# A change to a kernel

A Trainium2 kernel in Tile. Each change is traced through the code before it is run; then its result is given, and at the end why.

## The inputs

From the reference program:

~~~python
D_MODEL = 1024
BATCH = 1
SEQ = 256
DEPTH = 2
N_A_LAYERS = DEPTH // 2
N_B_LAYERS = DEPTH - N_A_LAYERS
CHUNK = 128
A_EXPAND = 2
A_WIDTH = A_EXPAND * D_MODEL
A_GROUPS = 16
A_GROUP_DIM = A_WIDTH // A_GROUPS
HEAD_DIM = 64
N_Q_HEADS = D_MODEL // HEAD_DIM
N_KV_HEADS = max(1, N_Q_HEADS // 8)
Q_PER_KV = N_Q_HEADS // N_KV_HEADS
B_WIDTH = N_Q_HEADS * HEAD_DIM
KV_WIDTH = N_KV_HEADS * HEAD_DIM
WINDOW = 128
ROPE_THETA = 10000.0
EPS = 1e-5
N_MIXERS = 2
N_RET_LAYERS = (DEPTH + 1) // 2
N_MLA_LAYERS = DEPTH // 2
DN_ALPHA = (2.0 * DEPTH) ** 0.25
DN_BETA = (8.0 * DEPTH) ** -0.25
LN_EPS = 1e-5
ROPE_BASE = 10000.0
RET_HEADS = 4
RET_DK = D_MODEL // RET_HEADS
RET_DV = 2 * RET_DK
RET_HK = RET_HEADS * RET_DK
RET_HV = RET_HEADS * RET_DV
RET_IN = 2 * RET_HK + 2 * RET_HV
RET_CHUNK = 128
MLA_HEADS = 8
MLA_NOPE = 128
MLA_ROPE = 64
MLA_VDIM = 128
MLA_Q_RANK = 384
MLA_KV_RANK = 256
MLA_IN = MLA_Q_RANK + MLA_KV_RANK + MLA_ROPE
MLA_QBLOCK = 128
PEER_HEADS = 8
def setup_inputs(seed=0):
    out = dict(first_inputs(seed))
    for name, value in second_inputs(seed + 1).items():
        if name != "x":
            out[name + "_2"] = value
    return out
def setup_inputs(seed=0):
    import zlib
    import numpy as np
    out = dict(_drawn_inputs(seed))
    spreads = {}
    factors = {'a_norm_g': 5.345,
     'a_ln_g': 8.0,
     'a_ln_b': 8.0,
     'a_bs': 8.0,
     'kv_norm_g': 8.0,
     'b_kv': 4.573,
     'b_norm_g': 8.0,
     'b_bq': 8.0,
     'b_sinks': 3.894,
     'ret_gn_g_2': 8.0,
     'ret_gn_b_2': 8.0,
     'mla_q_norm_2': 8.0,
     'mla_kv_norm_2': 8.0,
     'peer_u_2': 2.94}
    for name, (base, spread) in spreads.items():
        noise = np.random.default_rng([zlib.crc32(name.encode()), seed]).standard_normal(out[name].shape)
        drawn = base * np.exp(spread * noise) if base else spread * noise
        out[name] = __import__('jax').numpy.asarray(drawn.astype(out[name].dtype))
    for name, factor in factors.items():
        out[name] = (out[name] * factor).astype(out[name].dtype)
    return out
~~~

## The kernel

This version passes the check below.

~~~python
import math
from contextlib import ExitStack
import numpy as np
import concourse.bass as bass
import concourse.tile as tile
from concourse import mybir
from concourse._compat import with_exitstack
F32 = mybir.dt.float32
F32R = mybir.dt.float32r
F16 = mybir.dt.float16
I32 = mybir.dt.int32
U32 = mybir.dt.uint32
AF = mybir.ActivationFunctionType
ALU = mybir.AluOpType
AX = mybir.AxisListType
D = 1024
KB = 8
EPS = 1e-5
ALPHA = 4.0 ** 0.25
NEG = -3.0e38
NCAND = [16 // (a + 1) for a in range(16)]
NC50 = sum(NCAND)
AHEAD = 300
NSPLIT = 5
U1 = 16
U2 = 64
PASSES = ((0, 64, 64, 7), (64, 64, 62, 7))
NT = 8
GSCALE = 2.0 ** 15
class Net:
    def __init__(s, ctx, tc, aps):
        s.ctx, s.tc, s.nc, s.d = ctx, tc, tc.nc, aps
        nc = s.nc
        s.cp = ctx.enter_context(tc.tile_pool(name="consts", bufs=1))
        s.wps = [ctx.enter_context(tc.tile_pool(name="weights", bufs=2))]
        s.turn = 0
        tc.cur_priority += 2 * AHEAD
        s.sp = ctx.enter_context(tc.tile_pool(name="small", bufs=4))
        s.ps = ctx.enter_context(tc.tile_pool(name="psum", bufs=4, space=bass.MemoryType.PSUM))
        s.xh = s.cp.tile([128, KB, 256], F32R, name="xh")
        s.xl = s.cp.tile([128, KB, 256], F32R, name="xl")
        s.iota = s.cp.tile([128, 128], F32, name="iota")
        nc.gpsimd.iota(s.iota, pattern=[[1, 128]], base=0, channel_multiplier=0,
                       allow_small_or_imprecise_dtypes=True)
        s.ident = s.cp.tile([128, 128], F32, name="ident")
        nc.gpsimd.memset(s.ident, 1.0)
        nc.gpsimd.affine_select(s.ident, s.ident, pattern=[[1, 128]], compare_op=ALU.is_equal, fill=0.0,
                                base=0, channel_multiplier=-1)
        s.eps = s.cp.tile([128, 1], F32, name="eps")
        nc.vector.memset(s.eps, EPS)
        s.al = [s.cp.tile([128, 128], F32R, name=f"al{i}") for i in range(2)]
        with tc.tile_pool(name="pal", bufs=1) as p:
            al = p.tile([128, 128], F32, name="al")
            nc.vector.tensor_scalar(al, s.ident, ALPHA, None, op0=ALU.mult)
            s.split(s.al[0], s.al[1], al)
    def phase(s, es, name):
        s.wps.append(es.enter_context(s.tc.tile_pool(name="w" + name, bufs=2)))
        es.callback(s.wps.pop)
        return es.enter_context(s.tc.tile_pool(name=name, bufs=1))
    def mm(s, tag="mm"):
        p = s.ps.tile([128, 512], F32, name="mm", tag=tag, bufs=4)
        return p
    @staticmethod
    def weave(main, side):
        n = 0
        for j, f in enumerate(main):
            f()
            want = (j + 1) * len(side) // len(main)
            for g in side[n:want]:
                g()
            n = want
    def accs(s):
        return [[s.ps.tile([128, 512], F32, name="acc", tag="acc", bufs=4) for _ in range(2)]
                for _ in range(2)]
    def unit(s, ap, cut=512):
        nc, n = s.nc, ap.shape[-1]
        wp = s.wps[s.turn % len(s.wps)]
        s.turn += 1
        parts = []
        with s.tc.high_priority(AHEAD):
            w = wp.tile([128, 1024], F32, name="w", tag="w", bufs=3)
            nc.sync.dma_start(w[:, :n], ap)
            for c in range(0, n, cut):
                m = min(cut, n - c)
                wh = wp.tile([128, 512], F32R, name="wh", tag="wh", bufs=NSPLIT)
                wl = wp.tile([128, 512], F32R, name="wl", tag="wl", bufs=NSPLIT)
                s.split(wh[:, :m], wl[:, :m], w[:, c:c + m])
                parts.append((wh, wl))
        return [cut, parts]
    @staticmethod
    def cols(w, c0, n):
        cut, parts = w
        hi, lo = parts[c0 // cut]
        c = c0 % cut
        return hi[:, c:c + n], lo[:, c:c + n]
    def split(s, hi, lo, src):
        s.nc.scalar.copy(hi, src)
        s.nc.vector.tensor_tensor(lo, src, hi.bitcast(F32), op=ALU.subtract)
    def mm3(s, out, a, b, start, stop):
        s.nc.tensor.matmul(out, a[0], b[0], start=start, stop=False)
        s.nc.tensor.matmul(out, a[0], b[1], start=False, stop=False)
        s.nc.tensor.matmul(out, a[1], b[0], start=False, stop=stop)
    def bcast(s, pool, ap, n, name, **kw):
        t = pool.tile([128, n], F32, name=name, **kw)
        s.nc.sync.dma_start(t, bass.AP(tensor=ap.tensor, offset=ap.offset, ap=[[0, 128], [1, n]]))
        return t
    def transposes(s, src, n):
        p = s.mm()
        for j in range(n):
            s.nc.tensor.transpose(p[:, j * 128:(j + 1) * 128], src(j), s.ident)
        return p
    def split_t(s, src, xh, xl, nk=KB):
        for tt in range(2):
            s.split_rows(src(tt), tt, xh, xl, nk)
    def split_rows(s, row, tt, xh, xl, nk=KB):
        for k0 in range(0, nk, 4):
            n = min(4, nk - k0)
            p = s.transposes(lambda j: row[:, (k0 + j) * 128:(k0 + j) * 128 + 128], n)
            pv = p[:, :n * 128].rearrange("p (k t) -> p k t", t=128)
            s.split(xh[:, k0:k0 + n, tt * 128:(tt + 1) * 128],
                    xl[:, k0:k0 + n, tt * 128:(tt + 1) * 128], pv)
    def rstd_of(s, ss, scale):
        sd = s.sp.tile([128, 1], F32, name="sd")
        s.nc.scalar.activation(sd, ss, AF.Sqrt, bias=s.eps, scale=scale)
        r = s.sp.tile([128, 1], F32, name="rstd")
        s.nc.vector.reciprocal(r, sd)
        return r
    def rms(s, pool, x):
        trash = pool.tile([128, x.shape[-1]], F32, name="trash", tag="trash", bufs=1)
        ss = s.sp.tile([128, 1], F32, name="ss")
        s.nc.scalar.activation(trash, x, AF.Square, accum_out=ss)
        return s.rstd_of(ss, 1.0 / x.shape[-1])
    def aggregate(s, st):
        mv = s.sp.tile([128, 2], F32, name="bnmv")
        s.nc.vector.bn_aggr(mv, st)
        return mv[:, 0:1], s.rstd_of(mv[:, 1:2], 1.0)
    def moments(s, chunks):
        st = s.sp.tile([128, len(chunks), 6], F32, name="bnst")
        for i, c in enumerate(chunks):
            s.nc.vector.bn_stats(st[:, i, :], c)
        return s.aggregate(st)
    def o1(s, units, n_units, lhs, outs, n=512):
        per = 1024 // n
        nk = n_units * per
        for u in range(n_units):
            s.o1_unit(s.unit(units(u)), u, nk, lhs, outs, n)
    def o1_unit(s, w, u, nk, lhs, outs, n=512):
        per = 1024 // n
        for j in range(per):
            k = u * per + j
            for tt in range(2):
                sl = slice(tt * 128, tt * 128 + 128)
                s.mm3(outs[tt], (lhs[0][:, k, sl], lhs[1][:, k, sl]),
                      s.cols(w, j * n, n), k == 0, k == nk - 1)
    def o2(s, w, j0, nk, rhs, out):
        for k in range(nk):
            s.mm3(out, s.cols(w, (j0 + k) * 128, 128), (rhs[0][:, k, :], rhs[1][:, k, :]), k == 0, k == nk - 1)
    def out_unit(s, acc, w, y, first, last):
        for n in range(2):
            for tt in range(2):
                s.mm3(acc[tt][n], (y[0][:, tt * 128:tt * 128 + 128], y[1][:, tt * 128:tt * 128 + 128]),
                      s.cols(w, n * 512, 512), first, last)
    def rope(s, pool, dst, src, cos, sin, nh, half):
        nc = s.nc
        n = nh * half
        c = cos[:, None, :].to_broadcast([128, nh, half])
        si = sin[:, None, :].to_broadcast([128, nh, half])
        x1, x2 = src[:, :, :half], src[:, :, half:]
        t = [pool.tile([128, 512], F32, name=f"rp{i}", tag=f"rp{i}", bufs=1) for i in range(4)]
        t = [a[:, :n].rearrange("p (h d) -> p h d", d=half) for a in t]
        nc.vector.tensor_tensor(t[0], x1, c, op=ALU.mult)
        nc.vector.tensor_tensor(t[1], x2, si, op=ALU.mult)
        nc.vector.tensor_tensor(t[2], x2, c, op=ALU.mult)
        nc.vector.tensor_tensor(t[3], x1, si, op=ALU.mult)
        nc.vector.tensor_tensor(dst[:, :, :half], t[0], t[1], op=ALU.subtract)
        nc.vector.tensor_tensor(dst[:, :, half:], t[2], t[3], op=ALU.add)
    def skip_path(s, acc):
        for tt in range(2):
            sl = slice(tt * 128, tt * 128 + 128)
            for n in range(2):
                for j in range(4):
                    k = n * 4 + j
                    o = acc[tt][n][:, j * 128:j * 128 + 128]
                    s.nc.tensor.matmul(o, s.xh[:, k, sl], s.al[0], start=j == 0, stop=False)
                    s.nc.tensor.matmul(o, s.xh[:, k, sl], s.al[1], start=False, stop=False)
                    s.nc.tensor.matmul(o, s.xl[:, k, sl], s.al[0], start=False, stop=False)
    def post_ln(s, room, acc, g_ap, b_ap):
        nc = s.nc
        g, b = room[0], room[1]
        for t, ap in ((g, g_ap), (b, b_ap)):
            nc.sync.dma_start(t, bass.AP(tensor=ap.tensor, offset=ap.offset, ap=[[0, 128], [1, D]]))
        for tt in range(2):
            r = room[2 + tt]
            mu, rstd = s.moments(acc[tt])
            for n in range(2):
                c = slice(n * 512, n * 512 + 512)
                nc.vector.scalar_tensor_tensor(r[:, c], acc[tt][n], mu, g[:, c], op0=ALU.subtract, op1=ALU.mult)
                nc.vector.scalar_tensor_tensor(r[:, c], r[:, c], rstd, b[:, c], op0=ALU.mult, op1=ALU.add)
        return room[2:]
    def next_x(s, rows):
        s.split_t(lambda tt: rows[tt], s.xh, s.xl)
    def gmlp(s, h):
        s.h = h
        nc, d = s.nc, s.d
        with ExitStack() as es:
            p = s.phase(es, "pa")
            with s.tc.high_priority():
                for tt in range(2):
                    nc.sync.dma_start(s.h[:, tt, :], d["x"][tt * 128:tt * 128 + 128, :])
                g = s.bcast(p, d["a_norm_g"], D, "ang")
                xn = p.tile([128, 2, D], F32, name="xn")
                for tt in range(2):
                    r = s.rms(p, s.h[:, tt, :])
                    nc.vector.scalar_tensor_tensor(xn[:, tt, :], s.h[:, tt, :], r, g, op0=ALU.mult, op1=ALU.mult)
                s.next_x([xn[:, tt, :] for tt in range(2)])
            X = (s.xh, s.xl)
            v = p.tile([128, 2, 2048], F32, name="v")
            st = p.tile([128, 2, 4, 6], F32, name="vst")
            for c in range(4):
                outs = [s.mm(), s.mm()]
                s.o1(lambda u: d["a_v"][c * 4 + u], 4, X, outs)
                for tt in range(2):
                    nc.scalar.copy(v[:, tt, c * 512:(c + 1) * 512], outs[tt])
                    nc.vector.bn_stats(st[:, tt, c, :], outs[tt])
            lg = s.bcast(p, d["a_ln_g"], 2048, "lg")
            lb = s.bcast(p, d["a_ln_b"], 2048, "lb")
            bs = s.bcast(p, d["a_bs"], 2048, "bs")
            wsT = p.tile([128, 16, 128], F32, name="wsT")
            nc.sync.dma_start(wsT, d["a_wsT"].rearrange("s (g t) -> s g t", t=128))
            nc.gpsimd.affine_select(wsT, wsT, pattern=[[0, 16], [1, 128]], compare_op=ALU.is_ge,
                                    fill=0.0, base=0, channel_multiplier=-1)
            mv = [s.aggregate(st[:, tt]) for tt in range(2)]
            def norm_v(c):
                cc = slice(c * 512, c * 512 + 512)
                for tt in range(2):
                    vt = v[:, tt, cc]
                    nc.vector.scalar_tensor_tensor(vt, vt, mv[tt][0], lg[:, cc], op0=ALU.subtract, op1=ALU.mult)
                    nc.vector.scalar_tensor_tensor(vt, vt, mv[tt][1], lb[:, cc], op0=ALU.mult, op1=ALU.add)
            acc = s.accs()
            def gate(f):
                gp = s.mm()
                s.o2(s.unit(d["a_g"][f]), 0, KB, X, gp[:, :256])
                sg = p.tile([128, 256], F32, name="sg", bufs=2)
                nc.scalar.activation(sg, gp[:, :256], AF.Silu)
                up = s.mm()
                s.o2(s.unit(d["a_u"][f]), 0, KB, X, up[:, :256])
                ug = p.tile([128, 256], F32, name="ug", bufs=3)
                nc.vector.tensor_tensor(ug, up[:, :256], sg, op=ALU.mult)
                return ug
            ys = {}
            def mix(f, ug):
                sv = s.mm()
                for tt in range(2):
                    nc.tensor.matmul(sv[:, tt * 128:tt * 128 + 128], v[:, tt, f * 128:(f + 1) * 128],
                                     wsT[:, f, :], start=True, stop=True)
                y = p.tile([128, 2, 128], F32, name="y", bufs=2)
                nc.vector.tensor_tensor(y, sv[:, :256].rearrange("p (c t) -> p c t", t=128),
                                        bs[:, None, f * 128:(f + 1) * 128].to_broadcast([128, 2, 128]), op=ALU.add)
                y = y.rearrange("p c t -> p (c t)")
                nc.vector.tensor_tensor(y, y, ug, op=ALU.mult)
                yh = p.tile([128, 256], F32R, name="yh", bufs=3)
                yl = p.tile([128, 256], F32R, name="yl", bufs=3)
                s.split(yh, yl, y)
                ys[f] = (yh, yl)
            def out(f):
                s.out_unit(acc, s.unit(d["a_out"][f]), ys.pop(f), f == 0, f == 15)
            norm_v(0)
            ugs = {0: gate(0)}
            for f in range(16):
                if f + 1 < 16:
                    ugs[f + 1] = gate(f + 1)
                if f % 4 == 1 and f < 12:
                    norm_v(f // 4 + 1)
                mix(f, ugs.pop(f))
                if f:
                    out(f - 1)
            out(15)
            s.residual(acc)
    def residual(s, acc, *only):
        for tt in only or range(2):
            for n in range(2):
                hs = s.h[:, tt, n * 512:(n + 1) * 512]
                s.nc.vector.tensor_tensor(hs, hs, acc[tt][n], op=ALU.add)
    def swa(s):
        nc, d = s.nc, s.d
        with ExitStack() as es:
            p = s.phase(es, "pb")
            kg = s.bcast(p, d["kv_norm_g"], D, "kg")
            bg = s.bcast(p, d["b_norm_g"], D, "bg")
            fg = s.bcast(p, d["final_norm_g"], D, "fg")
            bkv = s.bcast(p, d["b_kv"], 256, "bkv")
            bq = s.bcast(p, d["b_bq"], D, "bq")
            sink = s.bcast(p, d["b_sinks"], 16, "sink")
            cs = p.tile([128, 2, 2, 32], F32, name="cs")
            nc.sync.dma_start(cs, d["swa_cs"].rearrange("p (a t f) -> p a t f", a=2, t=2))
            zero = p.tile([128, 512], F32, name="zero")
            nc.gpsimd.memset(zero, 0.0)
            mask = [p.tile([128, 512], F32, name=f"mask{i}") for i in range(2)]
            nc.gpsimd.affine_select(mask[0].rearrange("p (h j) -> p h j", j=128),
                                    zero.rearrange("p (h j) -> p h j", j=128),
                                    pattern=[[0, 4], [-1, 128]], compare_op=ALU.is_ge, fill=NEG, base=0,
                                    channel_multiplier=1)
            m1 = mask[1].rearrange("p (h c j) -> p h c j", h=2, c=2)
            z1 = zero.rearrange("p (h c j) -> p h c j", h=2, c=2)
            nc.gpsimd.affine_select(m1[:, :, 0, :], z1[:, :, 0, :], pattern=[[0, 2], [1, 128]],
                                    compare_op=ALU.is_gt, fill=NEG, base=0, channel_multiplier=-1)
            nc.gpsimd.affine_select(m1[:, :, 1, :], z1[:, :, 1, :], pattern=[[0, 2], [-1, 128]],
                                    compare_op=ALU.is_ge, fill=NEG, base=0, channel_multiplier=1)
            x2 = [p.tile([128, KB, 256], F32R, name=f"x2{i}", tag="xy", bufs=2) for i in range(2)]
            for tt in range(2):
                r = s.rms(p, s.h[:, tt, :])
                for gain, xh, xl in ((kg, x2[0], x2[1]), (bg, s.xh, s.xl)):
                    xk = p.tile([128, D], F32, name="xk", bufs=2)
                    nc.vector.scalar_tensor_tensor(xk, s.h[:, tt, :], r, gain, op0=ALU.mult, op1=ALU.mult)
                    s.split_rows(xk, tt, xh, xl)
            X = (s.xh, s.xl)
            kv = p.tile([128, 2, 256], F32, name="kv")
            kd = p.tile([128, 2, 2, 2, 64], F32, name="kd")
            outs = [s.mm("acc"), s.mm("acc")]
            s.o1(lambda u: d["b_kvw"][u], 2, x2, [o[:, :256] for o in outs], n=256)
            for tt in range(2):
                nc.vector.tensor_tensor(kv[:, tt, :], outs[tt][:, :256], bkv, op=ALU.add)
                s.rope(p, kd[:, tt, :, 0, :], kv[:, tt, :128].rearrange("p (h d) -> p h d", d=64),
                       cs[:, 0, tt, :], cs[:, 1, tt, :], 2, 32)
                nc.scalar.copy(kd[:, tt, :, 1, :], kd[:, tt, :, 0, :])
            kT = p.tile([128, 2, 256], F32, name="kT")
            tp = s.transposes(lambda j: kd[:, j % 2, j // 2].rearrange("p a d -> p (a d)"), 4)
            nc.scalar.copy(kT, tp.rearrange("p (h t) -> p h t", t=256))
            qT = p.tile([128, 8, 256], F32, name="qT")
            sinks = sink.rearrange("p (k j a) -> p k a j", k=2, a=2)
            PT = [p.tile([128, 1 + c, 2, 2, 4, 128], F32, name=f"PT{c}") for c in range(2)]
            def q_units(c):
                outs = [s.mm("acc"), s.mm("acc")]
                return outs, [lambda u=u: s.o1_unit(s.unit(d["b_q"][c * 4 + u]), u, KB, X, outs) for u in range(4)]
            def q_rope(c, outs):
                cc = slice(c * 512, c * 512 + 512)
                for tt in range(2):
                    q = p.tile([128, 512], F32, name="q", bufs=2)
                    nc.vector.tensor_tensor(q, outs[tt], bq[:, cc], op=ALU.add)
                    q3 = q.rearrange("p (h d) -> p h d", d=64)
                    s.rope(p, q3, q3, cs[:, 0, tt, :], cs[:, 1, tt, :], 8, 32)
                    tp = s.transposes(lambda j: q[:, j * 128:j * 128 + 128], 4)
                    nc.scalar.copy(qT[:, c * 4:c * 4 + 4, tt * 128:tt * 128 + 128],
                                   tp.rearrange("p (k t) -> p k t", t=128))
            def attend(ch, kvh, a, j0):
                nh, nk = (4, 1) if ch == 0 else (2, 2)
                sc = s.mm()
                b = a * 64
                for j in range(nh):
                    nc.tensor.matmul(sc[:, j * nk * 128:(j + 1) * nk * 128],
                                     qT[b:b + 64, kvh * 4 + j0 + j, ch * 128:ch * 128 + 128],
                                     kT[b:b + 64, kvh, 0:nk * 128], start=True, stop=True)
                sm = p.tile([128, 512], F32, name="sm", bufs=3)
                nc.vector.scalar_tensor_tensor(sm, sc, 0.125, mask[ch], op0=ALU.mult, op1=ALU.add)
                s3 = sm.rearrange("p (h k) -> p h k", h=nh)
                st = p.tile([128, 6, 4], F32, name="swst", bufs=3)
                mx, nm, den, es_ = (st[:, i, :nh] for i in range(4))
                sk = sinks[:, kvh, a, j0:j0 + nh]
                nc.vector.tensor_reduce(mx, s3, axis=AX.X, op=ALU.max)
                nc.vector.tensor_tensor(mx, mx, sk, op=ALU.max)
                nc.vector.tensor_scalar(nm, mx, -1.0, None, op0=ALU.mult)
                nc.vector.tensor_tensor(es_, sk, mx, op=ALU.subtract)
                nc.scalar.activation(es_, es_, AF.Exp)
                for j in range(nh):
                    nc.scalar.activation(s3[:, j, :], s3[:, j, :], AF.Exp, bias=nm[:, j:j + 1],
                                         accum_out=den[:, j:j + 1])
                nc.vector.tensor_tensor(den, den, es_, op=ALU.add)
                nc.vector.reciprocal(den, den)
                nc.vector.tensor_tensor(s3, s3, den[:, :, None].to_broadcast([128, nh, nk * 128]), op=ALU.mult)
                tp = s.transposes(lambda j: sm[:, j * 128:j * 128 + 128], 4)
                nc.scalar.copy(PT[ch][:, :, kvh, a, j0:j0 + nh, :], tp.rearrange("p (j c q) -> p c j q", c=nk, q=128))
            heads = lambda kvh: [lambda ch=ch, a=a, j0=j0: attend(ch, kvh, a, j0)
                                 for ch in range(2) for a in range(2) for j0 in range(0, 4, 4 - 2 * ch)]
            yh, yl = (p.tile([128, 8, 256], F32R, name=f"y{i}", tag="xy", bufs=2) for i in range(2))
            sg = p.tile([128, 8, 256], F32, name="sg")
            def g_unit(f):
                gp = s.mm("acc")
                s.o2(s.unit(d["b_g"][f]), 0, KB, X, gp[:, :256])
                nc.scalar.activation(sg[:, f, :], gp[:, :256], AF.Silu)
            def values(kvh, ch):
                o = s.mm()
                for a in range(2):
                    for c in range(1 + ch):
                        nc.tensor.matmul(o[a * 64:a * 64 + 64, :], kv[:, c, 128 + kvh * 64:192 + kvh * 64],
                                         PT[ch][:, c, kvh, a].rearrange("p j q -> p (j q)"),
                                         start=c == 0, stop=c == ch)
                bl, sl = slice(kvh * 4, kvh * 4 + 4), slice(ch * 128, ch * 128 + 128)
                y = sg[:, bl, sl]
                nc.vector.tensor_tensor(y, y, o.rearrange("p (j q) -> p j q", q=128), op=ALU.mult)
                s.split(yh[:, bl, sl], yl[:, bl, sl], y)
            o0, u0 = q_units(0)
            s.weave(u0, [])
            o1, u1 = q_units(1)
            q_rope(0, o0)
            s.weave(u1, heads(0)[:2])
            q_rope(1, o1)
            s.weave([lambda f=f: g_unit(f) for f in range(8)], heads(0)[2:] + heads(1))
            for kvh in range(2):
                for ch in range(2):
                    values(kvh, ch)
            acc = s.accs()
            for f in range(8):
                s.out_unit(acc, s.unit(d["b_out"][f]), (yh[:, f, :], yl[:, f, :]), f == 0, f == 7)
            for tt in range(2):
                s.residual(acc, tt)
                r = s.rms(p, s.h[:, tt, :])
                nc.vector.scalar_tensor_tensor(s.h[:, tt, :], s.h[:, tt, :], r, fg, op0=ALU.mult, op1=ALU.mult)
                s.split_rows(s.h[:, tt, :], tt, s.xh, s.xl)
    def tables(s, tp):
        nc, d = s.nc, s.d
        s.cos = tp.tile([128, 2, 128], F32, name="cos")
        s.sin = tp.tile([128, 2, 128], F32, name="sin")
        s.cs32 = s.cp.tile([128, 2, 2, 32], F32, name="cs32")
        with s.tc.tile_pool(name="ptab", bufs=1) as p:
            inv = s.bcast(p, d["inv_freq"], 128, "inv")
            pi = p.tile([128, 2], I32, name="pi")
            nc.sync.dma_start(pi, d["pos"])
            pf = p.tile([128, 2], F32, name="pf")
            nc.vector.tensor_copy(pf, pi)
            ang = p.tile([128, 2, 128], F32, name="ang")
            for tt in range(2):
                nc.vector.tensor_scalar(ang[:, tt, :], inv, pf[:, tt:tt + 1], None, op0=ALU.mult)
            n = p.tile([128, 2, 128], F32, name="n")
            ni = p.tile([128, 2, 128], I32, name="ni")
            nc.vector.tensor_scalar(n, ang, 1.0 / (2 * math.pi), None, op0=ALU.mult)
            nc.vector.tensor_copy(ni, n)
            nc.vector.tensor_copy(n, ni)
            c1 = 6.28125
            c2 = float(np.float32(np.round((2 * math.pi - c1) * 2 ** 21) / 2 ** 21))
            c3 = 2 * math.pi - c1 - c2
            f2 = lambda t: t.rearrange("p a f -> p (a f)")
            for c in (c1, c2, c3):
                nc.vector.scalar_tensor_tensor(f2(ang), f2(n), -c, f2(ang), op0=ALU.mult, op1=ALU.add)
            for op, c in ((ALU.is_gt, -2 * math.pi), (ALU.is_lt, 2 * math.pi)):
                lim = math.pi if op == ALU.is_gt else -math.pi
                nc.vector.tensor_scalar(n, ang, lim, c, op0=op, op1=ALU.mult)
                nc.vector.tensor_tensor(ang, ang, n, op=ALU.add)
            lim = 3.1415925
            nc.vector.tensor_scalar(ang, ang, lim, -lim, op0=ALU.min, op1=ALU.max)
            nc.scalar.activation(s.sin, ang, AF.Sin)
            nc.vector.tensor_scalar(n, ang, -1.0, None, op0=ALU.mult)
            nc.vector.tensor_tensor(n, n, ang, op=ALU.max)
            nc.vector.tensor_scalar(n, n, -1.0, math.pi / 2, op0=ALU.mult, op1=ALU.add)
            nc.scalar.activation(s.cos, n, AF.Sin)
            nc.vector.tensor_copy(s.cs32[:, 0], s.cos[:, :, 0:128:4])
            nc.vector.tensor_copy(s.cs32[:, 1], s.sin[:, :, 0:128:4])
    def retention(s):
        nc, d = s.nc, s.d
        with ExitStack() as es:
            p = s.phase(es, "pc")
            s.tables(p)
            l = s.bcast(p, d["decay"], 8, "l")
            y, w, m, q0 = (p.tile([128, 8], F32, name=f"lg{i}") for i in range(4))
            nc.scalar.activation(y, l, AF.Exp)
            nc.vector.tensor_scalar(w, y, -1.0, 1.0, op0=ALU.mult, op1=ALU.add)
            nc.scalar.activation(q0, w, AF.Ln)
            nc.vector.tensor_scalar(w, w, -1.0, None, op0=ALU.add)
            nc.vector.tensor_scalar(m, w, 0.0, None, op0=ALU.is_equal)
            nc.vector.tensor_tensor(w, w, m, op=ALU.add)
            nc.vector.reciprocal(w, w)
            nc.vector.tensor_tensor(q0, q0, w, op=ALU.mult)
            nc.vector.tensor_tensor(q0, q0, m, op=ALU.subtract)
            lgam = p.tile([128, 8], F32, name="lgam")
            nc.vector.scalar_tensor_tensor(lgam, q0, -1.0, y, op0=ALU.mult, op1=ALU.mult)
            nc.vector.tensor_scalar(m, m, -2.0, None, op0=ALU.mult)
            nc.vector.tensor_tensor(m, m, y, op=ALU.mult)
            nc.vector.tensor_tensor(lgam, lgam, m, op=ALU.add)
            dl = p.tile([128, 2, 256], F32, name="dl")
            nc.gpsimd.iota(dl, pattern=[[-128, 2], [1, 256]], base=0, channel_multiplier=-1,
                           allow_small_or_imprecise_dtypes=True)
            dp = p.tile([128, 512], F32, name="dp")
            dn = p.tile([128, 512], F32, name="dn")
            d2 = dl.rearrange("p a n -> p (a n)")
            nc.vector.tensor_scalar(dp, d2, 0.0, None, op0=ALU.max)
            nc.vector.tensor_scalar(dn, d2, -1.0, 0.0, op0=ALU.mult, op1=ALU.max)
            dec = p.tile([128, 4, 512], F32, name="dec")
            for h in range(4):
                nc.vector.tensor_scalar(d2, dn, lgam[:, 4 + h:5 + h], None, op0=ALU.mult)
                nc.vector.scalar_tensor_tensor(d2, dp, lgam[:, h:h + 1], d2, op0=ALU.mult, op1=ALU.add)
                nc.scalar.activation(dec[:, h, :], d2, AF.Exp)
            X = (s.xh, s.xl)
            qk = [p.tile([128, 8, 256], F32, name=f"qk{i}") for i in range(2)]
            for c in range(4):
                outs = [s.mm(), s.mm()]
                s.o1(lambda u: d["r_qk"][c * 4 + u], 4, X, outs)
                for tt in range(2):
                    ro = p.tile([128, 512], F32, name="ro", bufs=2)
                    r3 = ro.rearrange("p (h d) -> p h d", d=256)
                    s.rope(p, r3, outs[tt].rearrange("p (h d) -> p h d", d=256), s.cos[:, tt, :], s.sin[:, tt, :],
                           2, 128)
                    tp = s.transposes(lambda j: ro[:, j * 128:j * 128 + 128], 4)
                    nc.scalar.activation(qk[c // 2][:, (c % 2) * 4:(c % 2) * 4 + 4, tt * 128:tt * 128 + 128],
                                         tp.rearrange("p (k t) -> p k t", t=128), AF.Copy,
                                         scale=1.0 if c < 2 else 1.0 / 16)
            S = p.tile([128, 4, 2, 256], F32, name="S")
            for h in range(4):
                sc = s.mm()
                for mt in range(2):
                    for k in range(2):
                        nc.tensor.matmul(sc[:, mt * 256:mt * 256 + 256], qk[1][:, h * 2 + k, mt * 128:mt * 128 + 128],
                                         qk[0][:, h * 2 + k, :], start=k == 0, stop=k == 1)
                nc.vector.tensor_tensor(S[:, h].rearrange("p m n -> p (m n)"), sc, dec[:, h, :], op=ALU.mult)
            v = p.tile([128, 2, 4, 512], F32, name="v")
            yn = p.tile([128, 2, 4, 512], F32, name="yn")
            for h in range(4):
                outs = [s.mm(), s.mm()]
                s.o1(lambda u: d["r_v"][h * 4 + u], 4, X, outs)
                for tt in range(2):
                    nc.scalar.copy(v[:, tt, h, :], outs[tt])
                for nt in range(2):
                    yp = s.mm()
                    for mt in range(2):
                        nc.tensor.matmul(yp, S[:, h, mt, nt * 128:nt * 128 + 128], v[:, mt, h, :],
                                         start=mt == 0, stop=mt == 1)
                    mu, rstd = s.moments([yp])
                    nc.vector.tensor_scalar(yn[:, nt, h, :], yp, mu, rstd, op0=ALU.subtract, op1=ALU.mult)
            gng = p.tile([128, 16], F32, name="gng")
            gnb = p.tile([128, 16], F32, name="gnb")
            nc.sync.dma_start(gng, d["gn_g"])
            nc.sync.dma_start(gnb, d["gn_b"])
            acc = s.accs()
            s.skip_path(acc)
            ys = {}
            def gate(f):
                gp = s.mm()
                s.o2(s.unit(d["r_g"][f]), 0, KB, X, gp[:, :256])
                sg = p.tile([128, 256], F32, name="sg", bufs=2)
                nc.scalar.activation(sg, gp[:, :256], AF.Silu)
                tp = s.transposes(lambda j: yn[:, j, f // 4, (f % 4) * 128:(f % 4) * 128 + 128], 2)
                y = p.tile([128, 256], F32, name="y", bufs=2)
                nc.scalar.activation(y, tp[:, :256], AF.Identity, scale=gng[:, f:f + 1], bias=gnb[:, f:f + 1])
                nc.vector.tensor_tensor(y, y, sg, op=ALU.mult)
                yh = p.tile([128, 256], F32R, name="yh", bufs=4)
                yl = p.tile([128, 256], F32R, name="yl", bufs=4)
                s.split(yh, yl, y)
                ys[f] = (yh, yl)
            for f in range(18):
                if f < 16:
                    gate(f)
                if f > 1:
                    s.out_unit(acc, s.unit(d["r_out"][f - 2]), ys.pop(f - 2), False, f == 17)
            room = p.tile([128, 4, D], F32, name="room")
            s.next_x(s.post_ln([room[:, j, :] for j in range(4)], acc, d["ln_mix_g"][0], d["ln_mix_b"][0]))
    def mla(s):
        nc, d = s.nc, s.d
        with ExitStack() as es:
            p = s.phase(es, "pe")
            qg = s.bcast(p, d["mla_q_norm"], 384, "qg")
            kg = s.bcast(p, d["mla_kv_norm"], 256, "kg")
            cos, sin = s.cs32[:, 0], s.cs32[:, 1]
            acc = s.accs()
            for k in range(KB):
                w = s.unit(d["m_in"][k], 384)
                for tt in range(2):
                    sl = slice(tt * 128, tt * 128 + 128)
                    for n, (c0, c1) in enumerate(((0, 384), (384, 704))):
                        s.mm3(acc[tt][n][:, :c1 - c0], (s.xh[:, k, sl], s.xl[:, k, sl]),
                              s.cols(w, c0, c1 - c0), k == 0, k == KB - 1)
            cq = p.tile([128, 2, 384], F32, name="cq")
            ck = p.tile([128, 2, 256], F32, name="ck")
            kr = p.tile([128, 2, 2, 64], F32, name="kr")
            for tt in range(2):
                r = s.rms(p, acc[tt][0][:, :384])
                nc.vector.scalar_tensor_tensor(cq[:, tt, :], acc[tt][0][:, :384], r, qg, op0=ALU.mult, op1=ALU.mult)
                r = s.rms(p, acc[tt][1][:, :256])
                nc.vector.scalar_tensor_tensor(ck[:, tt, :], acc[tt][1][:, :256], r, kg, op0=ALU.mult, op1=ALU.mult)
                s.rope(p, kr[:, tt, 0:1, :], acc[tt][1][:, None, 256:320], cos[:, tt, :], sin[:, tt, :], 1, 32)
                nc.scalar.copy(kr[:, tt, 1, :], kr[:, tt, 0, :])
            cqT = [p.tile([128, 3, 256], F32R, name=f"cqT{i}") for i in range(2)]
            ckT = [p.tile([128, 2, 256], F32R, name=f"ckT{i}") for i in range(2)]
            s.split_t(lambda tt: cq[:, tt], cqT[0], cqT[1], 3)
            s.split_t(lambda tt: ck[:, tt], ckT[0], ckT[1], 2)
            krT = p.tile([128, 256], F32, name="krT")
            tp = s.transposes(lambda j: kr[:, j].rearrange("p a d -> p (a d)"), 2)
            nc.scalar.copy(krT, tp[:, :256])
            qnT = p.tile([128, 8, 256], F32, name="qnT")
            knT = p.tile([128, 8, 256], F32, name="knT")
            qrT = p.tile([128, 4, 256], F32, name="qrT")
            v = p.tile([128, 2, D], F32, name="v")
            outs = [s.mm(), s.mm()]
            k = 0
            for u in range(2):
                n = 2 if u == 0 else 1
                w = s.unit(d["m_uqr"][:, u * 1024:u * 1024 + n * 512])
                for j in range(n):
                    for tt in range(2):
                        sl = slice(tt * 128, tt * 128 + 128)
                        s.mm3(outs[tt], (cqT[0][:, k, sl], cqT[1][:, k, sl]),
                              s.cols(w, j * 512, 512), k == 0, k == 2)
                    k += 1
            for tt in range(2):
                ro = p.tile([128, 512], F32, name="ro", bufs=2)
                s.rope(p, ro.rearrange("p (h d) -> p h d", d=64), outs[tt].rearrange("p (h d) -> p h d", d=64),
                       cos[:, tt, :], sin[:, tt, :], 8, 32)
                tp = s.transposes(lambda j: ro[:, j * 128:j * 128 + 128], 4)
                nc.scalar.copy(qrT[:, :, tt * 128:tt * 128 + 128], tp.rearrange("p (k t) -> p k t", t=128))
            for u in range(4):
                w = s.unit(d["m_uqn"][u], 384)
                o = s.mm()
                for j in range(2):
                    s.o2(w, j * 3, 3, cqT, o[:, j * 256:j * 256 + 256])
                nc.scalar.copy(qnT[:, u * 2:u * 2 + 2, :], o.rearrange("p (h t) -> p h t", t=256))
            for u in range(2):
                w = s.unit(d["m_ukn"][u])
                for j0 in range(0, 4, 2):
                    o = s.mm()
                    for j in range(2):
                        s.o2(w, (j0 + j) * 2, 2, ckT, o[:, j * 256:j * 256 + 256])
                    nc.scalar.copy(knT[:, u * 4 + j0:u * 4 + j0 + 2, :], o.rearrange("p (h t) -> p h t", t=256))
            vp = s.accs()
            for k in range(2):
                w = s.unit(d["m_uv"][k])
                s.out_unit(vp, w, (ckT[0][:, k, :], ckT[1][:, k, :]), k == 0, k == 1)
            for tt in range(2):
                for n in range(2):
                    nc.scalar.copy(v[:, tt, n * 512:(n + 1) * 512], vp[tt][n])
            scale = 192.0 ** -0.5
            oh = p.tile([128, 8, 256], F32R, name="oh")
            ol = p.tile([128, 8, 256], F32R, name="ol")
            for h0 in range(0, 8, 2):
                PT = p.tile([128, 2, 2, 2, 128], F32, name="PT", bufs=2)
                for j in range(2):
                    hh = h0 + j
                    sc = s.mm()
                    for qt in range(2):
                        sl = slice(qt * 128, qt * 128 + 128)
                        o = sc[:, qt * 256:qt * 256 + 256]
                        nc.tensor.matmul(o, qnT[:, hh, sl], knT[:, hh, :], start=True, stop=False)
                        nc.tensor.matmul(o, qrT[j * 64:j * 64 + 64, hh // 2, sl], krT[j * 64:j * 64 + 64, :],
                                         start=False, stop=True)
                    st = p.tile([128, 2, 2], F32, name="mst", bufs=3)
                    nm, den = st[:, 0, :], st[:, 1, :]
                    nc.vector.tensor_reduce(nm, sc.rearrange("p (h k) -> p h k", h=2), axis=AX.X, op=ALU.max)
                    nc.vector.tensor_scalar(nm, nm, -scale, None, op0=ALU.mult)
                    P = p.tile([128, 2, 256], F32, name="P", bufs=3)
                    for qt in range(2):
                        nc.scalar.activation(P[:, qt, :], sc[:, qt * 256:qt * 256 + 256], AF.Exp, bias=nm[:, qt:qt + 1],
                                             scale=scale, accum_out=den[:, qt:qt + 1])
                    nc.vector.reciprocal(den, den)
                    nc.vector.tensor_tensor(P, P, den[:, :, None].to_broadcast([128, 2, 256]), op=ALU.mult)
                    tp = s.transposes(lambda i: P[:, i // 2, (i % 2) * 128:(i % 2) * 128 + 128], 4)
                    nc.scalar.copy(PT[:, j], tp.rearrange("p (a c q) -> p c a q", a=2, c=2))
                o = s.mm()
                for j in range(2):
                    hh = h0 + j
                    for c in range(2):
                        nc.tensor.matmul(o[:, j * 256:j * 256 + 256], v[:, c, hh * 128:hh * 128 + 128],
                                         PT[:, j, c].rearrange("p a q -> p (a q)"), start=c == 0, stop=c == 1)
                s.split(oh[:, h0:h0 + 2, :], ol[:, h0:h0 + 2, :], o.rearrange("p (h t) -> p h t", t=256))
            acc = s.accs()
            s.skip_path(acc)
            for f in range(8):
                s.out_unit(acc, s.unit(d["m_out"][f]), (oh[:, f, :], ol[:, f, :]), False, f == 7)
            room = p.tile([128, 4, D], F32, name="room")
            s.next_x(s.post_ln([room[:, j, :] for j in range(4)], acc, d["ln_mix_g"][1], d["ln_mix_b"][1]))
    def route(s, p, tt, s16, i16, tabs, scratch):
        nc = s.nc
        flat = scratch.rearrange("p b t -> p (b t)")
        take = lambda o, *shape: flat[:, o:o + math.prod(shape)].rearrange(
            *{2: ("p (a b) -> p a b",), 3: ("p (a b c) -> p a b c",)}[len(shape)],
            **dict(zip("abc", shape)))
        S4 = s16.rearrange("p (h c) k -> p h c k", c=2)
        I4 = i16.rearrange("p (h c) k -> p h c k", c=2)
        cse = take(0, 2, 8, NC50)
        cs, ce = cse[:, 0], cse[:, 1]
        rm = take(1024, 5, 128)
        e1, ts, pf, e = (rm[:, j, :].rearrange("p (h k) -> p h k", k=16) for j in range(4))
        e = rm[:, 3, :]
        pu = rm[:, 4, :].bitcast(U32).rearrange("p (h k) -> p h k", k=16)
        nc.vector.tensor_scalar(e1, I4[:, :, 0, :], 128.0, None, op0=ALU.mult)
        for dst, a1, a2 in ((cs, S4[:, :, 0, :], S4[:, :, 1, :]), (ce, e1, I4[:, :, 1, :])):
            o = 0
            for a in range(8):
                n = NCAND[a]
                nc.vector.tensor_tensor(dst[:, :, o:o + n], a1[:, :, a:a + 1].to_broadcast([128, 8, n]),
                                        a2[:, :, 0:n], op=ALU.add)
                o += n
            nc.vector.tensor_tensor(dst[:, :, o:], a1[:, :, 8:16], a2[:, :, 0:1].to_broadcast([128, 8, 8]),
                                    op=ALU.add)
        yield
        for h in range(8):
            s.top16(flat[:, 1728:1792], ts[:, h, :], pu[:, h, :], cs[:, h, :])
            yield
        nc.vector.tensor_copy(pf, pu)
        oh = take(1792, 16, NC50)
        for h in range(8):
            nc.vector.tensor_tensor(oh, s.iota[:, None, :NC50].to_broadcast([128, 16, NC50]),
                                    pf[:, h, :, None].to_broadcast([128, 16, NC50]), op=ALU.is_equal)
            nc.vector.tensor_tensor(oh, oh, ce[:, h, None, :].to_broadcast([128, 16, NC50]), op=ALU.mult)
            nc.vector.tensor_reduce(e[:, h * 16:h * 16 + 16], oh, axis=AX.X, op=ALU.add)
            yield
        gei = take(2688, 5, 128)
        ei, g = gei[:, 3:, :].bitcast(I32), gei[:, :3, :]
        nc.vector.tensor_copy(ei[:, 0, :], e)
        nc.vector.tensor_scalar(ei[:, 1, :], ei[:, 0, :], 127, None, op0=ALU.bitwise_and)
        nc.vector.tensor_scalar(ei[:, 0, :], ei[:, 0, :], 7, None, op0=ALU.logical_shift_right)
        nc.vector.tensor_copy(g[:, 0:2, :], ei)
        g3 = g[:, 2, :].rearrange("p (h k) -> p h k", k=16)
        nc.vector.tensor_tensor(g3, ts, ts[:, :, 0:1].to_broadcast([128, 8, 16]), op=ALU.subtract)
        nc.scalar.activation(g3, g3, AF.Exp)
        den = p.tile([128, 8], F32, name="den")
        nc.vector.tensor_reduce(den, g3, axis=AX.X, op=ALU.add)
        nc.vector.reciprocal(den, den)
        nc.vector.tensor_tensor(g3, g3, den[:, :, None].to_broadcast([128, 8, 16]), op=ALU.mult)
        tp = s.transposes(lambda j: g[:, j, :], 3)
        sl = slice(tt * 128, tt * 128 + 128)
        nc.vector.tensor_copy(tabs[0][:, sl], tp[:, :128])
        nc.vector.tensor_copy(tabs[1][:, sl], tp[:, 128:256])
        rest = rm[:, 4, :]
        nc.vector.tensor_scalar(rest, tp[:, 256:384], GSCALE, None, op0=ALU.mult)
        for j in range(2):
            part = tabs[2][:, j, sl]
            nc.vector.tensor_copy(part, rest)
            if j == 0:
                nc.vector.tensor_tensor(rest, rest, part, op=ALU.subtract)
    def top16(s, rest, vals, idx, src):
        nc = s.nc
        rest = rest[:, :src.shape[-1]]
        nc.vector.max(vals[:, 0:8], src)
        nc.vector.max_index(idx[:, 0:8], vals[:, 0:8], src)
        nc.vector.match_replace(rest, vals[:, 0:8], src, NEG)
        nc.vector.max(vals[:, 8:16], rest)
        nc.vector.max_index(idx[:, 8:16], vals[:, 8:16], rest)
    def peer(s, i):
        nc, d = s.nc, s.d
        with ExitStack() as es:
            pw = es.enter_context(s.tc.tile_pool(name=f"pw{i}", bufs=1))
            X = (s.xh, s.xl)
            hst = pw.tile([128, 128, 256], F32, name="hst")
            tabs = [pw.tile([128, 256], F32, name=f"tab{j}") for j in range(2)]
            tabs.append(pw.tile([128, 2, 256], F16, name="tabg"))
            p = pw
            si = hst[:, 116:120, :].rearrange("p (t a) (x k) -> p t a x k", a=2, k=16)
            rest = hst[:, 115, :]
            s16 = [si[:, t, 0] for t in range(2)]
            i16 = [si[:, t, 1].bitcast(U32) for t in range(2)]
            skv = hst[:, 120:, :].rearrange("p b t -> p (b t)")
            nc.sync.dma_start(skv, d[f"p_sk{i}"])
            def u_block(b):
                hp = s.mm("acc")
                s.o2(s.unit(d[f"p_u{i}"][b]), 0, KB, X, hp[:, :256])
                nc.scalar.activation(hst[:, b, :], hp[:, :256], AF.Gelu)
            def q_unit(c):
                sk = skv[:, c * 128:c * 128 + 128]
                qp = s.mm()
                s.o2(s.unit(d[f"p_q{i}"][c]), 0, KB, X, qp[:, :256])
                qT = p.tile([128, 256], F32, name="qT", tag="wd", bufs=4)
                nc.scalar.copy(qT, qp[:, :256])
                sc = s.mm()
                for tt in range(2):
                    o = sc[:, tt * 128:tt * 128 + 128]
                    nc.tensor.matmul(o, qT[:, tt * 128:tt * 128 + 128], sk, start=True, stop=True)
                ss = p.tile([128, 256], F32, name="ss", tag="wd", bufs=4)
                nc.scalar.copy(ss, sc[:, :256])
                for tt in range(2):
                    s.top16(rest[:, tt * 128:tt * 128 + 128], s16[tt][:, c, :], i16[tt][:, c, :],
                            ss[:, tt * 128:tt * 128 + 128])
            def v_block(b):
                wh = p.tile([128, 256], F32R, name="wdh", tag="wd", bufs=4)
                wl = p.tile([128, 256], F32R, name="wdl", tag="wd", bufs=4)
                s.split(wh, wl, hst[:, b, :])
                s.out_unit(acc, s.unit(d[f"p_v{i}"][b]), (wh, wl), False, b == 127)
            def gate(t0, b0, nb, act):
                gp = s.gates(p, t0, b0, nb, tabs, t0 // NT * act % 8 < act)
                hv = hst[:, b0:b0 + nb, t0:t0 + NT].rearrange("p b t -> p t b")
                nc.vector.scalar_tensor_tensor(hv, gp[:, :NT * nb].rearrange("p (t b) -> p t b", b=nb), 1.0 / GSCALE, hv,
                                               op0=ALU.mult, op1=ALU.mult)
            s.weave([lambda c=c: q_unit(c) for c in range(16)], [lambda b=b: u_block(b) for b in range(U1)])
            steps = []
            for tt in range(2):
                i16f = si[:, tt, 1]
                nc.vector.tensor_copy(i16f, i16[tt])
                g = s.route(p, tt, s16[tt], i16f, tabs, hst[:, 86 + 14 * tt:100 + 14 * tt, :])
                steps += [lambda g=g: next(g, None)] * 18
            s.weave([lambda b=b: u_block(b) for b in range(U1, U2)], steps)
            blocks = [lambda b=b: u_block(b) for b in range(U2, 128)]
            for b0, nb, n, act in PASSES:
                s.weave(blocks[:n], [lambda t=t: gate(t, b0, nb, act) for t in range(0, 256, NT)])
                blocks = blocks[n:]
                if b0 == 0:
                    for f in blocks:
                        f()
                    acc = s.accs()
                    s.skip_path(acc)
                    blocks = [lambda b=b: v_block(b) for b in range(128)]
            for f in blocks:
                f()
            room = [hst[:, 4 * j:4 * j + 4, :].rearrange("p b t -> p (b t)") for j in range(4)]
            rows = s.post_ln(room, acc, d["ln_ffn_g"][i], d["ln_ffn_b"][i])
            if i == 0:
                s.next_x(rows)
            else:
                for tt in range(2):
                    nc.sync.dma_start(s.out[tt * 128:tt * 128 + 128, :], rows[tt])
    def gates(s, p, t0, b0, nb, tabs, act):
        nc = s.nc
        i1t, i2t, gt = tabs
        sl = slice(t0, t0 + NT)
        a = p.tile([128, NT, 128], F16, name="ga", tag="ga", bufs=2)
        if act:
            for j0 in range(0, NT, 4):
                q = p.tile([128, 4, 128], F32, name="gq", tag="gq", bufs=1)
                for j in range(4):
                    t = t0 + j0 + j
                    nc.scalar.activation(q[:, j, :], s.iota, AF.Square, scale=-1.0, bias=i2t[:, t:t + 1])
                nc.scalar.activation(a[:, j0:j0 + 4, :], q, AF.Relu, scale=-1.0, bias=1.0)
        else:
            nc.vector.tensor_tensor(a, s.iota[:, None, :].to_broadcast([128, NT, 128]),
                                    i2t[:, sl, None].to_broadcast([128, NT, 128]), op=ALU.is_equal)
        e = p.tile([128, NT, nb], F16, name="ge1", tag="g3", bufs=2)
        nc.vector.tensor_tensor(e, s.iota[:, None, b0:b0 + nb].to_broadcast([128, NT, nb]),
                                i1t[:, sl, None].to_broadcast([128, NT, nb]), op=ALU.is_equal)
        b = p.tile([128, 2, NT, nb], F16, name="gb", tag="g2", bufs=2)
        nc.vector.tensor_tensor(b, e[:, None].to_broadcast([128, 2, NT, nb]),
                                gt[:, :, sl, None].to_broadcast([128, 2, NT, nb]), op=ALU.mult)
        gp = s.mm()
        for j in range(NT):
            for k in range(2):
                nc.tensor.matmul(gp[:, j * nb:(j + 1) * nb], a[:, j, :], b[:, k, j, :], start=k == 0, stop=k == 1)
        return gp
@with_exitstack
def tile_net(ctx: ExitStack, tc: tile.TileContext, aps, out):
    s = Net(ctx, tc, aps)
    s.out = out[0]
    with tc.tile_pool(name="first", bufs=1) as p:
        h = p.tile([128, 2, D], F32, name="h")
        s.gmlp(h)
        s.swa()
    s.retention()
    s.peer(0)
    s.mla()
    s.peer(1)
def _o1(w):
    k, n = w.shape
    return w.reshape(k // 256, 2, 128, n // 512, 512).transpose(3, 0, 2, 1, 4).reshape(-1, 128, 1024)
def _o2(w):
    k, n = w.shape
    return w.reshape(k // 128, 128, n // 128, 128).transpose(2, 1, 0, 3).reshape(n // 128, 128, k)
def _rows(w):
    return w.reshape(-1, 128, w.shape[-1])
def _layouts(a):
    L = {}
    L["x"] = a["x"][0]
    wi = a["a_w_in"][0]
    L["a_norm_g"] = a["a_norm_g"][0]
    L["a_u"], L["a_v"], L["a_g"] = _o2(wi[:, :2048]), _o1(wi[:, 2048:4096]), _o2(wi[:, 4096:])
    L["a_ln_g"], L["a_ln_b"] = a["a_ln_g"][0], a["a_ln_b"][0]
    L["a_wsT"] = a["a_ws"][0].transpose(2, 0, 1).reshape(128, 2048)
    L["a_bs"] = a["a_bs"][0].reshape(2048)
    L["a_out"] = _rows(a["a_w_out"][0])
    L["kv_norm_g"], L["b_kv"] = a["kv_norm_g"], a["b_kv"]
    L["b_kvw"] = a["w_kv"].reshape(2, 4, 128, 256).transpose(0, 2, 1, 3).reshape(2, 128, 1024)
    L["b_norm_g"] = a["b_norm_g"][0]
    L["b_q"], L["b_g"] = _o1(a["b_w_in"][0][:, :1024]), _o2(a["b_w_in"][0][:, 1024:])
    L["b_bq"], L["b_sinks"] = a["b_bq"][0], a["b_sinks"][0]
    L["b_out"] = _rows(a["b_w_out"][0])
    L["final_norm_g"] = a["final_norm_g"]
    L["pos"] = a["positions_2"].reshape(2, 128).T
    rw = a["ret_w_in_2"][0]
    L["r_qk"], L["r_v"], L["r_g"] = _o1(rw[:, :2048]), _o1(rw[:, 2048:4096]), _o2(rw[:, 4096:])
    L["decay"] = a["ret_log1m_decay_2"][0].reshape(8)
    L["gn_g"] = a["ret_gn_g_2"][0].reshape(16, 128).T
    L["gn_b"] = a["ret_gn_b_2"][0].reshape(16, 128).T
    L["r_out"] = _rows(a["ret_w_out_2"][0])
    L["m_in"] = _rows(a["mla_w_in_2"][0])
    L["mla_q_norm"], L["mla_kv_norm"] = a["mla_q_norm_2"][0], a["mla_kv_norm_2"][0]
    uq = a["mla_w_uq_2"][0].reshape(3, 128, 8, 192)
    L["m_uqn"] = uq[..., :128].reshape(3, 128, 4, 2, 128).transpose(2, 1, 3, 0, 4).reshape(4, 128, 768)
    L["m_uqr"] = uq[..., 128:].transpose(1, 0, 2, 3).reshape(128, 1536)
    uk = a["mla_w_ukv_2"][0].reshape(2, 128, 8, 256)
    L["m_ukn"] = uk[..., :128].reshape(2, 128, 2, 4, 128).transpose(2, 1, 3, 0, 4).reshape(2, 128, 1024)
    L["m_uv"] = uk[..., 128:].reshape(2, 128, 1024)
    L["m_out"] = _rows(a["mla_w_out_2"][0])
    for i in range(2):
        L[f"p_q{i}"] = _o2(a["peer_w_q_2"][i])
        L[f"p_sk{i}"] = a["peer_sub_keys_2"][i].reshape(16, 128, 128).transpose(2, 0, 1).reshape(128, 2048)
        L[f"p_u{i}"] = a["peer_u_2"][i].reshape(128, 128, 8, 128).transpose(0, 3, 2, 1).reshape(128, 128, 1024)
        L[f"p_v{i}"] = _rows(a["peer_v_2"][i])
    for n in ("ln_mix_g", "ln_mix_b", "ln_ffn_g", "ln_ffn_b"):
        L[n] = a[n + "_2"]
    return {k: np.ascontiguousarray(v) for k, v in L.items()}
def _constants():
    inv = lambda dh: np.float32(10000.0) ** (-np.arange(0, dh, 2, dtype=np.float32) / np.float32(dh))
    ang = np.arange(256, dtype=np.float32)[:, None] * inv(64)[None, :]
    cs = np.stack([np.cos(ang), np.sin(ang)]).astype(np.float32)
    return {"inv_freq": inv(256).astype(np.float32),
            "swa_cs": np.ascontiguousarray(cs.reshape(2, 2, 128, 32).transpose(2, 0, 1, 3).reshape(128, 128))}
def kernel(**inputs):
    import concourse.bacc as bacc
    from concourse.bass_utils import run_bass_kernel_spmd
    nc = bacc.Bacc("TRN2", target_bir_lowering=False, num_devices=1)
    arrays = {}
    for name, a in {**_layouts({k: np.asarray(v) for k, v in inputs.items()}), **_constants()}.items():
        arrays[f"in_{name}"] = a
    aps = {k[3:]: nc.dram_tensor(k, a.shape, mybir.dt.from_np(a.dtype), kind="ExternalInput").ap()
           for k, a in arrays.items()}
    out = nc.dram_tensor("out_0", (1, 256, 1024), F32, kind="ExternalOutput").ap()
    with tile.TileContext(nc) as tc:
        tile_net(tc, aps, out)
    r = run_bass_kernel_spmd(nc, [arrays], core_ids=[0])
    return r.results[0]["out_0"]
~~~

## The check

Each version is built for the chip and then run in the instruction-level simulator with its race detector on. The run must end, and the outputs must be finite and agree with the reference within bounds. A version can fail by a data race, a semaphore race, a deadlock, NaN or inf, wrong values, a read of memory that it has not written, or a refusal by the build. The simulator fills memory that was never written with NaN and refuses most reads of bytes that still belong to an earlier tile. Tile gives a tile its slot at its first write; tiles of one tag take their slots in the order in which the code first writes them, while other ready work may be reordered; a deadlock over slots is found when the kernel is built.

## Change 1, to the kernel above

~~~diff
--- before.py
+++ after.py
@@ -23,8 +23,8 @@
 AHEAD = 300
 NSPLIT = 5
 U1 = 16
-U2 = 64
-PASSES = ((0, 64, 64, 7), (64, 64, 62, 7))
+U2 = 60
+PASSES = ((0, 64, 68, 6), (64, 64, 63, 6))
 NT = 8
 GSCALE = 2.0 ** 15
 class Net:
~~~

### Trace

1. The diff has one hunk.
   - `U2` goes from 64 to 60. It bounds the `u_block` list woven with the route steps and starts the list `blocks` in `peer`.
   - `PASSES[0]` goes from `(0, 64, 64, 7)` to `(0, 64, 68, 6)`: blocks in the weave 64 to 68, `act` 7 to 6.
   - `PASSES[1]` goes from `(64, 64, 62, 7)` to `(64, 64, 63, 6)`: 63 `v_block` calls woven, `act` 6.
   - Touched are the tile `hst` [128, 128, 256], the tags `ga`, `gq`, `g3` and `g2`, and the PSUM tags `mm` and `acc`. No shape changes.

2. Route weave. Main is `range(U1, U2)` = blocks 16..59, 44 entries, and side is 2 × 18 = 36 steps. The last trip gives want = 44·36//44 = 36, so every step is issued. Does each generator finish? It yields once, then 8 times, then 8 times, and the 18th `next` runs the tail that fills `tabs`. The route scratch is `hst[:, 86:100]` and `hst[:, 100:114]`, while the woven blocks write at most index 59. Nothing overlaps, so this part closes.

3. Block count. `blocks` = `range(60, 128)` has 68 entries and the first pass takes n = 68, so `blocks[68:]` is empty and `for f in blocks: f()` does nothing. All 128 hidden blocks are issued by the end of the pass. The scratch at 86..113, 115 and 116..127 is overwritten only after the routes finish. That closes too.

4. Which blocks does a first-pass gate read? `hv = hst[:, b0:b0 + nb, t0:t0 + NT]` with b0 = 0 and nb = 64 covers blocks 0..63. It is the second tensor input and also the output of `scalar_tensor_tensor`. Blocks 0..15 come from the first weave and 16..59 from the second. Blocks 60..63 now sit at the head of this same weave. Are they issued before gate(0)?

5. `weave` by hand: len(main) = 68, and len(side) = 256/8 = 32.
   - j = 0: `u_block(60)`, want = 32//68 = 0.
   - j = 1: `u_block(61)`, want = 64//68 = 0.
   - j = 2: `u_block(62)`, want = 96//68 = 1, so gate(t0=0) is issued.
   - j = 3: `u_block(63)`, want = 128//68 = 1, nothing more.
   - j = 4: `u_block(64)`, want = 160//68 = 2, gate(8).
   - A middle trip, j = 33: `u_block(93)`, want = 1088//68 = 16, gate(120).
   - j = 67: `u_block(127)`, want = 32, gate(248).

   So gate(0) is traced one block too early: it reads `hst[:, 63, 0:8]` before `u_block(63)` has written it.

6. Could something else have written block 63 of `hst` by then? The writers of `hst` are `skv` (120..127), `s16`/`i16` in `si` (116..119), `rest` (115), the route scratch (86..113), and `u_block(b)` for b ≤ 62. None covers index 63. With dependencies taken from traced accesses, the later `u_block(63)` is a write after this read and cannot be moved in front of it. No schedule supplies the bytes.

7. What lies in those bytes in `peer(0)`? `hst` fills 128 KiB per partition and block 63 starts 63 KiB into it. The pool `pc` was released just before. It held `dec` 8, `qk` 16, `S` 8, `v` 16, `yn` 16 and `room` 16 KiB, besides the rope tiles, so this space most likely belonged to an earlier tile. If not, it is unwritten NaN fill; either way the read has no valid writer, and the read itself is met before any output.

8. Would the values survive if the read were let through? `u_block(63)` then writes all 256 columns of block 63, erasing the gated product for tokens 0..7 and leaving it ungated. That is a later, secondary effect. gate(8) onward follows `u_block(64)` and sees all of 0..63.

9. Second pass: gates on 64..127 are woven with `v_block(0..62)`, and `v_block` 63..127 follow. The last trip j = 62 gives want = 63·32//63 = 32, so every gate precedes `v_block(63)`, hence also 64 and up. That part closes.

10. `act` = 6: `t0 // NT * 6 % 8` runs 0, 6, 4, 2, so one gate in four takes the vector form. Both branches write all of `ga`, and `gq` is used only in the scalar branch. There is no space growth. PSUM tags keep 4 + 4 buffers of one bank, and the eight banks match the Trainium skill's PSUM page.

11. Weighing: the read of block 63 by gate(0) in `peer(0)` is certain on every schedule and comes first. The ungated block 63 is a consequence behind it. The forecast is a refusal for reading bytes that this tile has never had written.

Verdict before the run: it reads memory that it has not written, or goes out of bounds (chance of passing: 2 in 100).

### Result

The version read memory that it had not written, or went out of bounds.

~~~text
RuntimeError: Attempt to read data for sbuf tensor hst_5859 (id: 1151) accessed memory that's potentially conflicting with
  - qk1_3649 (line 482, id: 680)
~~~

## Trying a fix

Step 5 found it: `gate(0)` is traced ahead of `u_block(63)`. The message's reader is `hst_5859` (id 1151), and the stale bytes are those of retention's `qk1_3649` (id 680, line 482), which fits step 7. The repair tried here issues blocks 60 to 63 before any gate.

~~~diff
--- before.py
+++ after.py
@@ -776,5 +776,7 @@
             blocks = [lambda b=b: u_block(b) for b in range(U2, 128)]
             for b0, nb, n, act in PASSES:
-                s.weave(blocks[:n], [lambda t=t: gate(t, b0, nb, act) for t in range(0, 256, NT)])
+                lead = max(0, nb - U2) if b0 == 0 else 0
+                s.weave(blocks[:lead], [])
+                s.weave(blocks[lead:n], [lambda t=t: gate(t, b0, nb, act) for t in range(0, 256, NT)])
                 blocks = blocks[n:]
                 if b0 == 0:
~~~

With `lead` = 4, blocks 60 to 63 are issued first. The remaining 64 are woven with 32 gates, so `gate(0)` follows `u_block(65)` and reads only written blocks, in both `peer` calls. The second pass has `lead` = 0 and ends its gates at `v_block(62)`. `U2` and `PASSES` stay changed, and no tile or PSUM buffer is added. The remaining risk is a hidden fault in the changed `act` mix, which looks small. Chance of passing: 94 in 100.

The patched version passed the check.

The pass confirms that the read of block 63 ahead of its write is gone in both `peer` calls; the patched version was not run on a chip. The patch cures the fault, since all of blocks 0..63 are now issued before the first gate. It keeps `U2` and `PASSES` as changed, and gives up the weave of blocks 60..63 with gates: of the 68 blocks of the first pass, 64 are woven. Those 64 are blocks 64..127, woven with the 32 gates exactly as before the change; what remains of the change is the shorter route weave, the `act` of 6 and the second pass of 63 blocks. By step 5 only `gate(0)` came ahead of `u_block(63)`, so moving that one gate behind it would by the code also mend the order (not run).

## Why change 1 failed

The rule comes from the check: most reads of bytes that still belong to an earlier tile are refused, and this one was. The version before the change was protected by `U2 = 64`, which issued blocks 0..63 before the first pass began. By the code a chip would be harmed too: `u_block(63)` later overwrites the gated product of tokens 0..7 with ungated values (not run).

The trace in hindsight. Steps 4, 5 and 6 decided it, and they hold. Step 7 rested on a likelihood, "most likely belonged to an earlier tile"; the message settles that with a tile from the `pc` pool it listed. The second effect, in step 8 (block 63 left ungated for tokens 0..7), follows from the code but no run shows it. The patched version does not have it, because `u_block(63)` now comes before every gate.

To carry over. When a change moves the boundary between a completed loop and a woven one, compute at which trip each consumer is issued and check that the writer of every index it reads, here up to `b0 + nb - 1`, was issued by then.
